# A change to a kernel

A Trainium2 kernel in Tile for eight cores. Each change is traced through the code before it is run; then its result is given, and at the end why.

## The inputs

From the reference program:

~~~python
D_MODEL = 1024
BATCH = 1
SEQ = 512
DEPTH = 2
GRID_W = 64
D_FF = 2816
N_AB = (DEPTH + 1) // 2
N_C = DEPTH // 2
D_POOL = D_MODEL // 2
POOL_WINDOWS = (2, 4, 8, 16)
N_POOL_GROUPS = len(POOL_WINDOWS)
POOL_GROUP = D_POOL // N_POOL_GROUPS
D_SSM = D_MODEL - D_POOL
SSM_GROUP = 16
N_SSM_GROUPS = D_SSM // SSM_GROUP
SSM_STATE = 64
N_HEADS = 16
HEAD_DIM = D_MODEL // N_HEADS
D_ATTN = N_HEADS * HEAD_DIM
MAX_KH = 8
KW = 16
RMS_EPS = 1e-6
DT_MIN = 1e-3
DT_MAX = 1e-1
A_RE_MAX = -1e-4
kernel_name = 'hybrid_pool_s5_natten_macaron'
F32 = jnp.float32
_first_inputs = setup_float32
_narrow_inputs = setup_float32
~~~

The reference program's inputs, by name, type and shape, before any split over the cores:

~~~text
x: bfloat16 [1, 512, 1024]
norm_g: bfloat16 [2, 6, 1024]
ffn_w_gate: bfloat16 [2, 2, 1024, 2816]
ffn_w_up: bfloat16 [2, 2, 1024, 2816]
ffn_w_down: bfloat16 [2, 2, 2816, 1024]
ab_w_in: bfloat16 [1, 1024, 1024]
pool_w: bfloat16 [1, 4, 128, 128]
pool_scale: bfloat16 [1, 512]
ssm_A_re: bfloat16 [1, 2, 32, 64]
ssm_A_im: bfloat16 [1, 2, 32, 64]
ssm_log_dt: bfloat16 [1, 2, 32]
ssm_B_re: bfloat16 [1, 2, 32, 64, 16]
ssm_B_im: bfloat16 [1, 2, 32, 64, 16]
ssm_C_re: bfloat16 [1, 2, 32, 16, 64]
ssm_C_im: bfloat16 [1, 2, 32, 16, 64]
ssm_D: bfloat16 [1, 512]
ssm_w_glu: bfloat16 [1, 512, 512]
ssm_b_glu: bfloat16 [1, 512]
ab_w_out: bfloat16 [1, 1024, 1024]
na_w_qkv: bfloat16 [1, 1024, 3072]
na_rpb: bfloat16 [1, 16, 15, 31]
na_w_out: bfloat16 [1, 1024, 1024]
~~~

## The kernel

This version passes the check below. Parts that the changes do not touch are left out, as marked.

~~~python
import math
import ml_dtypes
import numpy as np
import concourse.bass as bass
from concourse import mybir
BF = mybir.dt.bfloat16
F32 = mybir.dt.float32
I32 = mybir.dt.int32
ALU = mybir.AluOpType
ACTF = mybir.ActivationFunctionType
AX = mybir.AxisListType
RG = [list(range(8))]
EPS = 1e-6
D = 1024
FF = 352
KT = [(0, 128), (128, 128), (256, 96)]
BLOCKS = [(0, [0, 1]), (1, [0, 1, 2]), (2, [1, 2, 3]), (3, [2, 3])]
TWO_PI_HI = 6.28125
TWO_PI_LO = 2.0 * math.pi - 6.28125
_8 = ("core_a", "core_b", "hbm")
def input_shard_spec():
    return {
# ... lines 23 to 39 left out
    ident = np.eye(128, dtype=np.float32)
    rev = ident[::-1]
    masks = []
    for b, ws in BLOCKS:
# ... lines 44 to 68 left out
def kernel(tc, ins, outs):
    nc = tc.nc
    V, S, G, T = nc.vector, nc.scalar, nc.gpsimd, nc.tensor
# ... lines 72 to 77 left out
    with ExitStack() as es:
        W = es.enter_context(tc.sbuf_pool(name="wts", bufs=1))
        P1 = es.enter_context(tc.sbuf_pool(name="per", bufs=1))
        WK = es.enter_context(tc.sbuf_pool(name="wk", bufs=2))
        PS = es.enter_context(tc.psum_pool(name="ps", bufs=1))
        def ps_gu(dt=F32, shape=None):
            return PS.tile(shape or [128, 512], dt, name="gu", tag="gu", bufs=3)
        def ps_dn(dt=F32, shape=None):
            return PS.tile(shape or [128, 512], dt, name="dn", tag="dn", bufs=3)
        def ps_mx(dt=F32, shape=None):
            return PS.tile(shape or [128, 512], dt, name="mx", tag="mx", bufs=2)
        def warm(n, w=512, ps=None):
            b = ps or ps_dn()
            for i in range(n):
                T.matmul(b[:, 0:w], ones[:], busy[:, 0:w], start=True, stop=True)
        dma = nc.sync.dma_start
        flow, gate = [], [None]
        SYNC = mybir.DependencyInfo(mybir.DependencyClass.Sync, mybir.DependencyReason.DATA)
        def bulk(**kw):
            d = nc.sync.dma_start(**kw)
            if gate[0]:
                tc.add_manual_dep(d.ins, gate[0].ins.name, SYNC, reason="load pacing")
                gate[0] = None
            if len(flow) >= 2:
                tc.add_manual_dep(d.ins, flow[-2].ins.name, SYNC, reason="load pacing")
            flow.append(d)
# ... lines 104 to 106 left out
        xa = P1.tile([64, 1024], BF, name="xa", tag="s_G1")
        dma(out=xa[:], in_=ins["x"][0])
        sm = P1.tile([128, 320], BF, name="sm")
        nc.scalar.dma_start(out=sm[:], in_=small_d[:])
        ident, rev, iota = sm[:, 0:128], sm[:, 128:256], sm[:, 256:320]
        gn = P1.tile([96, 128], BF, name="gn")
        dma(out=gn[:], in_=ins["norm_g"][:].rearrange("l i (k p) -> (l i k) p", p=128))
        ones = P1.tile([128, 128], BF, name="ones")
        V.memset(ones[:], 1.0)
        busy = P1.tile([128, 512], BF, name="busy")
        G.memset(busy[:], 1.0)
        half = P1.tile([128, 64], BF, name="half")
        V.memset(half[:], 0.5)
        ecst = P1.tile([128, 32], F32, name="ecst")
        V.memset(ecst[:], D * EPS)
        ebc = P1.tile([1, 2, 32], BF, name="ebc")
        EB = [ebc, ebc]
        def eps_bf(e, o):
            G.tensor_copy(o[:, 0], e)
            G.tensor_tensor(o[:, 1], e, o[:, 0], ALU.subtract)
        eps_bf(ecst[0:1], ebc)
        mhalf = P1.tile([128, 1], F32, name="mhalf")
        G.memset(mhalf[:], -0.5)
        pr = P1.tile([32, 128], BF, name="pr")
        V.memset(pr[:], 0.0)
        zz = P1.tile([2, 512], BF, name="zz")
        V.memset(zz[:], 0.0)
        ldt_b = P1.tile([128, 8], BF, name="ldt_b")
        def load_rows():
            for j, nm in ((0, "ssm_A_re"), (8, "ssm_A_im")):
                for hh in range(2):
                    nc.sync.dma_start(out=pr[j:j + 8, 64 * hh:64 * hh + 64], in_=ins[nm][0].rearrange("d g p -> (d g) p"))
            nc.sync.dma_start(out=ldt_b[:], in_=ins["ssm_log_dt"][0].rearrange("d g -> (d g)").partition_broadcast(128))
        wg, wu, wd = [], [], []
        def load_ffn(n, dma=bulk, dma2=None):
            l, i = n // 2, n % 2
            g = W.tile([128, 8, FF], BF, name=f"wg{n}", tag=f"wg{n % 3}")
            u = W.tile([128, 8, FF], BF, name=f"wu{n}", tag=f"wu{n % 3}")
            d = W.tile([128, 3, D], BF, name=f"wd{n}", tag=f"wd{n % 3}")
            gs = ins["ffn_w_gate"][l, i].rearrange("(k p) f -> p k f", p=128)
            us = ins["ffn_w_up"][l, i].rearrange("(k p) f -> p k f", p=128)
            def chunk(k0, k1, dma2=None):
                dma(out=g[:, k0:k1], in_=gs[:, k0:k1])
                (dma2 or dma)(out=u[:, k0:k1], in_=us[:, k0:k1])
            def down(after=None):
                ds_ = ins["ffn_w_down"][l, i]
                xs = [dma(out=d[:, k], in_=ds_[k * 128:k * 128 + 128]) for k in range(2)]
                xs.append(dma(out=d[0:96, 2], in_=ds_[256:352]))
                for x in xs if after else ():
                    tc.add_manual_dep(x.ins, after.ins.name, SYNC, reason="load pacing")
            for k in range(0, 4 if dma2 else 8, 2):
                chunk(k, k + 2, dma2)
            def rest(after):
                x = nc.sync.dma_start(out=g[:, 4:8], in_=gs[:, 4:8])
                tc.add_manual_dep(x.ins, after.ins.name, SYNC, reason="load pacing")
                dma(out=u[:, 4:8], in_=us[:, 4:8])
# ... lines 163 to 169 left out
        bst = P1.tile([128, 8, 16], BF, name="bst")
        cn1 = P1.tile([128, 128], BF, name="cn1")
        pr2 = P1.tile([32, 128], BF, name="pr2")
        V.memset(pr2[:], 0.0)
        brow = P1.tile([128, 512], BF, name="brow")
        wip = W.tile([128, 8, 128], BF, name="wip")
        wz = W.tile([128, 8, 128], BF, name="wz")
        wgr = W.tile([128, 64], BF, name="wgr")
        band = W.tile([128, 4, 512], BF, name="band")
# ... lines 179 to 192 left out
        def load_mix0():
            wgl = W.tile([128, 8, 512], BF, name="wgl")
            for r0 in (0, 4):
                bulk(out=wgl[64:128, r0:r0 + 4], in_=ins["ssm_w_glu"][0][r0 * 64:r0 * 64 + 256].rearrange("(r p) n -> p r n", p=64))
            wo0 = W.tile([128, 8, D], BF, name="wo0")
            for r0 in range(0, 8, 2):
                for hh in range(2):
                    o = 512 * hh + r0 * 64
                    bulk(out=wo0[64 * hh:64 * hh + 64, r0:r0 + 2], in_=ins["ab_w_out"][0][o:o + 128].rearrange("(r p) n -> p r n", p=64))
            ld.update(wgl=wgl, wo0=wo0)
        def load_rpb():
            scr = nc.dram_tensor("rpb_scr", [2, 512], BF)
            dma(out=scr[:], in_=zz[:])
            dma(out=scr[:, 16:481], in_=ins["na_rpb"][0].rearrange("h a b -> h (a b)"))
            Tt = [P1.tile([128, 8, 48], BF, name=f"a_T{hh}") for hh in range(2)]
            for hh in range(2):
                base = scr[:]
                for r in range(8):
                    src = bass.AP(base.tensor, base.offset + hh * 512 + r * 31, [[1, 16], [31, 8], [1, 48]])
                    dma(out=Tt[hh][16 * r:16 * r + 16], in_=src)
            ld.update(Tt=Tt)
        def load_mask():
            mask = W.tile([128, 1280], BF, name="mask", tag="wip")
            bulk(out=mask[:], in_=mask_d[:])
            ld.update(mask=mask)
        def load_attn():
            wqkv = W.tile([128, 8, 3, 128], BF, name="wqkv", tag="wgl")
            for j in range(3):
                bulk(out=wqkv[:, :, j], in_=ins["na_w_qkv"][0][:, bass.ds(pid * 128 + 1024 * j, 128)].rearrange("(k p) f -> p k f", p=128))
            ld.update(wqkv=wqkv)
        def load_wo1():
            wo1 = W.tile([128, 8, D], BF, name="wo1")
            for r0 in range(0, 8):
                bulk(out=wo1[:, r0], in_=ins["na_w_out"][0][r0 * 128:r0 * 128 + 128])
            ld.update(wo1=wo1)
        gT = P1.tile([128, 96], F32, name="gT")
        gG = P1.tile([128, 88], F32, name="gG")
        h, AG_, RV, E2, HG = [None] * 2, [None] * 2, [None] * 2, [None] * 2, [None] * 2
        def gb(l, i, src=None):
            c0 = (l * 6 + i) * 8
            return (src or gT)[:, c0:c0 + 8].unsqueeze(2).to_broadcast([128, 8, 32])
        def wk(shape, dt, nm, bufs=2):
            return WK.tile(shape, dt, name=nm, tag=nm, bufs=bufs)
        def bro(y):
            return y[:].unsqueeze(1).to_broadcast([128, 8, 32])
# ... lines 238 to 250 left out
        def sumsq(sq, ss, e=None):
            if e is not None:
                for j in range(2):
                    T.matmul(ss, ones[0:1], e[0:1, j], start=(j == 0), stop=False)
            for k in range(8):
                T.matmul(ss, ones[:], sq[:, k, :], start=(k == 0 and e is None), stop=(k == 7))
            return ss
        def gather(a, src):
            out = WK.tile([128, 8, 8, 32], BF, name="ag", tag=f"ag{a}", bufs=1)
            o3 = out[:].rearrange("p r k t -> p r (k t)")
            with tc.collective(replica_groups=RG, shared_outs=[o3], sems=1, stream=("g", a)) as cc:
                (sem,) = cc.sems
                inc = cc.remote_dma_broadcast_einops(o3, src[:].rearrange("p k t -> p (k t)"), remote_sem=sem, repeat="R p f -> S p R f")
                cc.wait_inc(sem, inc, acquire=[o3])
            AG_[a] = out
            last_trigger[0] = cc.last_trigger
        def gather_r(a, src, stream="r"):
            out = WK.tile([128, 8, 32], F32, name="rv", tag=f"rv{a}", bufs=1)
            with tc.collective(replica_groups=RG, shared_outs=[out[:]], sems=1, stream=stream) as cc:
                (sem,) = cc.sems
                inc = cc.remote_dma_broadcast_einops(out[:], src, remote_sem=sem, repeat="R p f -> S p R f")
                cc.wait_inc(sem, inc, acquire=[out[:]])
            RV[a] = out
            last_r[0] = cc.last_trigger
        def all_to_all(send, out, stream):
            with tc.collective(replica_groups=RG, shared_outs=[out], sems=1, stream=stream) as cc:
                (sem,) = cc.sems
                inc = cc.remote_dma_broadcast_einops(out, send, remote_sem=sem, rearrange="R p S f -> S p R f")
                cc.wait_inc(sem, inc, acquire=[out])
            last_trigger[0] = cc.last_trigger
        class Chain:
            fast = False
            def __init__(self, a, l, i, nl=None, ni=None, bank=None):
                self.bank = bank
                self.a, self.l, self.i, self.nl, self.ni = a, l, i, nl, ni
                self.e = ecst
                self.f = []
                self.sq = wk([128, 8, 32], BF, "sq", 3)
                self.tG = wk([128, 8, 32], F32, "tG")
                self.tB = wk([128, 8, 32], F32, "tB")
            def take(self, f, k0=0, k1=8):
                ks = slice(k0, k1)
                S.activation(self.sq[:, ks], f, ACTF.Square)
                self.f.append((ks, f))
                if self.ni is not None:
                    V.tensor_tensor(self.tB[:, ks], f, gb(self.l, self.i, gG)[:, ks], ALU.mult)
                if k0 == 0 and k1 < 8:
                    V.tensor_tensor(self.tG[:, ks], f, gb(self.l, self.i)[:, ks], ALU.mult)
                    self.f.pop()
            def one(self):
                self.sum()
                self.one_a1()
                self.one_a2()
                self.one_b()
            def sum(self):
                eb = None
                if self.fast:
                    eb = EB[self.a] if self.e is not ecst else ebc
                self.ss = sumsq(self.sq, self.bank[:, 256:288], eb)
            def one_a1(self):
                x = self.ss
                if not self.fast:
                    x = wk([128, 32], F32, "xx", 4)
                    V.tensor_tensor(x[:], self.ss, self.e[:], ALU.add)
                self.r = bro(rsq(x))
            def one_a2(self):
                a, r = self.a, self.r
                V.tensor_tensor(self.tB[:], self.tB[:], r, ALU.mult)
                hg = WK.tile([128, 8, 32], BF, name="hn", tag=f"hn{a}", bufs=2)
                self.hg = V.tensor_tensor(hg[:], HG[a][:], self.tB[:], ALU.add)
                gather(a, hg)
            def one_b1(self):
                a = self.a
                for ks, f in self.f:
                    V.tensor_tensor(self.tG[:, ks], f, gb(self.l, self.i)[:, ks], ALU.mult)
                V.tensor_tensor(self.tG[:], self.tG[:], self.r, ALU.mult)
                V.tensor_tensor(h[a][:], h[a][:], self.tG[:], ALU.add)
            def one_b(self):
                self.one_b1()
                self.square()
            def square(self):
                self.sq2 = wk([128, 8, 32], BF, "sq", 3)
                S.activation(self.sq2[:], h[self.a][:], ACTF.Square)
            def two(self):
                a = self.a
                ss = sumsq(self.sq2, self.bank[:, 288:320], ebc if self.fast else None)
                if not self.fast:
                    x = wk([128, 32], F32, "xx", 4)
                    V.tensor_scalar(x[:], ss, D * EPS, None, ALU.add)
                    ss = x[:]
                gather_r(a, rsq(ss)[:])
                E2[a] = wk([128, 32], F32, f"e2{a}")
                V.tensor_scalar(E2[a][:], ss, 144.0 * EPS, None, ALU.mult)
                EB[a] = wk([1, 2, 32], BF, f"eb{a}")
                eps_bf(E2[a][0:1], EB[a])
                n = self.nl * 6 + self.ni + 2
                if n < 12:
                    HG[a] = WK.tile([128, 8, 32], F32, name="hgf", tag=f"hgf{a}", bufs=1)
                    V.tensor_tensor(HG[a][:], h[a][:], gb(0, n), ALU.mult)
        def two64(sq2, ss, n):
# ... lines 351 to 356 left out
            for a in range(2):
# ... lines 358 to 361 left out
                if n < 12:
                    HG[a] = WK.tile([128, 8, 32], F32, name="hgf", tag=f"hgf{a}", bufs=1)
                    V.tensor_tensor(HG[a][:], h[a][:], gb(0, n), ALU.mult)
        class Ffn:
            def __init__(self, n, a):
                self.n, self.a = n, a
                self.act = WK.tile([128, 3, 256], BF, name="act", tag=f"act{a}", bufs=1)
                self.rec = []
                self.ag = AG_[a]
            def gu_k_outer(self):
                gs = [ps_gu() for _ in KT]
                for ks in (range(0, 4), range(4, 8)):
                    order = [(k, kt) for k in ks for kt in range(3)]
                    if ks[0]:
                        order = [(k, kt) for kt in range(3) for k in ks]
                    for k, kt in order:
                        f0, fn = KT[kt]
                        for j, w in enumerate((wg[self.n], wu[self.n])):
                            T.matmul(gs[kt][0:fn, j * 256:(j + 1) * 256], w[:, k, f0:f0 + fn], self.ag[:, :, k, :], start=(k == 0 and j == 0), stop=(k == 7 and j == 1))
                for kt in range(3):
                    self.glu(kt, gs[kt])
            def gu(self, kt):
                g = self.gu_mm(kt, 0)
                self.gu_mm(kt, 1, g)
                self.glu(kt, g)
            def gu_mm(self, kt, j, gu=None):
                n, ag = self.n, self.ag
                f0, fn = KT[kt]
                gu = gu or ps_gu()
                w = (wg[n], wu[n])[j]
                for k in range(8):
                    T.matmul(gu[0:fn, j * 256:(j + 1) * 256], w[:, k, f0:f0 + fn], ag[:, :, k, :], start=(k == 0), stop=(k == 7))
                return gu
            def glu(self, kt, gu):
                self.glu_a(kt, gu)
                self.glu_b(kt, gu)
            def glu_a(self, kt, gu):
                f0, fn = KT[kt]
                gr = wk([128, 256], BF, "gr", 2)
                V.tensor_tensor(gr[0:fn], gu[0:fn, 0:256], RV[self.a][0:fn].rearrange("p r t -> p (r t)"), ALU.mult)
                self.sg = wk([128, 256], BF, "sg", 2)
                S.activation(self.sg[0:fn], gr[0:fn], ACTF.Silu)
            def glu_b(self, kt, gu):
                f0, fn = KT[kt]
                V.tensor_tensor(self.act[0:fn, kt], self.sg[0:fn], gu[0:fn, 256:512], ALU.mult)
            def dn_mm(self, bank, q, kts):
                for kt in kts:
                    f0, fn = KT[kt]
                    for e in range(2):
                        dt = 2 * q + e
                        T.matmul(bank[:, e * 256:(e + 1) * 256], wd[self.n][0:fn, kt, dt * 128:(dt + 1) * 128], self.act[0:fn, kt], start=(kt == 0 and e == 0), stop=(kt == 2 and e == 1))
            def dn_out(self, bank, q):
                p, o = q // 2, 2 * (q % 2)
                if o == 0:
                    self.send = WK.tile([128, 8, 4, 32], BF, name="send", tag=f"send{p}", bufs=1)
                src = bank[:].rearrange("p (e s t) -> p e s t", e=2, s=8)
                dst = self.send[:, :, o:o + 2, :].rearrange("p s e t -> p e s t")
                self.sent = S.activation(dst, src, ACTF.Copy)
                if o:
                    rec = WK.tile([128, 8, 128], BF, name="rec", tag=f"rec{self.a}{p}", bufs=1)
                    all_to_all(self.send[:].rearrange("p s k t -> p s (k t)"), rec[:], ("a", self.a, p))
                    self.rec.append(rec)
            def dn(self, mid=lambda: None):
                bs = [ps_dn() for _ in range(3)]
                for q in range(3):
                    self.dn_mm(bs[q], q, (0, 1))
                for q in range(3):
                    self.dn_mm(bs[q], q, (2,))
                    self.dn_out(bs[q], q)
                mid()
                b3 = ps_dn()
                self.dn_mm(b3, 3, (0, 1, 2))
                self.dn_out(b3, 3)
            def chain(self, l, i, nl=None, ni=None):
                self.c = Chain(self.a, l, i, nl, ni)
                self.c.e = E2[self.a]
                return self.c
            def idsum(self, split=False):
# ... lines 440 to 442 left out
                for p in range(2):
                    if p and split:
                        fs[1] = ps_mx()
                    dst = fs[1][:, 0:128] if fs[1] is not None else bank[:, p * 128:p * 128 + 128]
                    for r in range(8):
                        T.matmul(dst, ident, self.rec[p][:, r, :], start=(r == 0), stop=(r == 7))
                    if split:
                        self.c.take((bank[:, 0:128] if p == 0 else dst).rearrange("p (k t) -> p k t", t=32), p * 4, p * 4 + 4)
# ... lines 451 to 453 left out
        def ssm_pre():
            prp = ps_mx(BF, [128, 32])
            T.transpose(prp[:], pr[:], ident[0:32, 0:32])
            prT = P1.tile([128, 32], F32, name="prT")
            V.tensor_copy(prT[:], prp[:])
            are_b, aim_b = prT[:, 0:8], prT[:, 8:16]
            iof = P1.tile([128, 64], F32, name="iof")
            V.tensor_copy(iof[:], iota)
            yield
            def t8(nm):
                return P1.tile([128, 8], F32, name=nm)
            def TT(*args):
                G.tensor_tensor(*args)
            def TS(*args):
                G.tensor_scalar(*args)
            dt_, ar, th, are = t8("s_dt"), t8("s_ar"), t8("s_th"), t8("s_are")
            S.activation(dt_[:], ldt_b[:], ACTF.Exp)
            mk = P1.tile([128, 9, 8], F32, name="s_mk")
            ak = P1.tile([128, 2, 72], F32, name="s_ak")
# ... lines 473 to 475 left out
            TT(mk[:], ar[:].unsqueeze(1).to_broadcast([128, 9, 8]), kb, ALU.mult)
            S.activation(mk[:], mk[:], ACTF.Exp)
            TT(th[:], aim_b, dt_[:], ALU.mult)
            def wrap(x, shape, parts, TT=TT, TS=TS):
                n = P1.tile(shape, I32, name="wn", tag="wn%d" % shape[-1])
                m = P1.tile(shape, F32, name="wm", tag="r2" if shape[-1] == 512 else "wm%d" % shape[-1])
                TS(n[:], x, 1.0 / (2 * math.pi), None, ALU.mult)
                for c in parts:
                    TS(m[:], n[:], c, None, ALU.mult)
                    TT(x, x, m[:], ALU.subtract)
# ... lines 486 to 491 left out
            IN = 0.99999
            def sincos(t, TS=TS):
                S.activation(t[:, 1], t[:, 0], ACTF.Sin, scale=0.5)
                S.activation(t[:, 1], t[:, 1], ACTF.Square)
                S.activation(t[:, 0], t[:, 0], ACTF.Sin, scale=IN)
                TS(t[:, 1], t[:, 1], -2.0, 1.0, ALU.mult, ALU.add)
            TT(de[:], are[:], are[:], ALU.mult)
            TT(q1[:], aim_b, aim_b, ALU.mult)
            TT(de[:], de[:], q1[:], ALU.add)
            V.reciprocal(de[:], de[:])
            yield
            sincos(ak)
            d0 = P1.tile([128, 8, 64], F32, name="s_d0")
            S.activation(d0[:], mk[:, 8].unsqueeze(2).to_broadcast([128, 8, 64]), ACTF.Copy)
            G.memset(d0[:, :, 0:1], 0.0)
            sel1 = P1.tile([128, 4, 240], BF, name="sel1")
            sel2 = P1.tile([128, 8, 176], BF, name="sel2")
            yield
            tab = P1.tile([128, 2, 512], F32, name="s_tab")
            V.tensor_tensor(tab[:, 0].rearrange("p (g c) -> p g c", c=64), phi[:].unsqueeze(2).to_broadcast([128, 8, 64]),
                            iof[:].unsqueeze(1).to_broadcast([128, 8, 64]), ALU.mult)
            wrap(tab[:, 0], [128, 512], (2 * math.pi,), V.tensor_tensor, V.tensor_scalar)
            L = P1.tile([128, 2, 9, 8], F32, name="s_L")
# ... lines 515 to 526 left out
            bsw = P1.tile([128, 8, 16], BF, name="bsw")
            S.activation(bsw[0:64], bst[64:128], ACTF.Copy, scale=-1.0)
            S.activation(bsw[64:128], bst[0:64], ACTF.Copy)
            bb1 = P1.tile([128, 8, 16], F32, name="s_bb1")
            bb2 = P1.tile([128, 8, 16], F32, name="s_bb2")
            tt = P1.tile([128, 8, 16], F32, name="s_tt")
# ... lines 533 to 540 left out
            Ca = P1.tile([128, 8, 16], BF, name="s_Ca")
            Cb = P1.tile([128, 8, 16], BF, name="s_Cb")
            sh = [128, 4, 8, 16]
            u1 = WK.tile(sh, F32, name="u1", tag="u1", bufs=1)
            u2 = P1.tile(sh, F32, name="u2", tag="u2")
            def lam(x, lo, reverse, gs):
                v = x[:, lo:lo + 8, gs]
                if reverse:
                    v = v[:, ::-1]
                return v.rearrange("p k g -> p g k").unsqueeze(3).to_broadcast(sh)
            def bc(x, gs):
                return x[:, gs].unsqueeze(2).to_broadcast(sh)
            brev, bm1, bm2 = [], [], []
            for d in range(2):
                gs = slice(4 * d, 4 * d + 4)
                B = P1.tile([128, 4, 15, 16], BF, name=f"s_Br{d}")
                j0 = 0 if d == 0 else 7
# ... lines 558 to 562 left out
            G.memset(sel1[:], 0.0)
            G.tensor_copy(sel1[:, :, 112:128], ident[:, 64:128].rearrange("p (g h) -> p g h", h=16))
            G.memset(sel2[:], 0.0)
            G.tensor_copy(sel2[:, :, 112:128], ident.rearrange("p (t h) -> p t h", h=16))
            cps = ps_mx(F32, [128, 2, 128])
            T.matmul(cps[:, 0, :], cn1[:], ident, start=True, stop=True)
            T.matmul(cps[0:64, 1, :], cn1[:, 64:128], ident, start=True, stop=True)
            T.matmul(cps[64:128, 1, :], cn1[:, 0:64], ident, start=True, stop=True)
            V.tensor_copy(Ca[0:64], cps[0:64, 0].rearrange("p (g h) -> p g h", h=16))
            V.tensor_scalar(Ca[64:128], cps[64:128, 0].rearrange("p (g h) -> p g h", h=16), -1.0, None, ALU.mult)
            V.tensor_scalar(Cb[:], cps[:, 1].rearrange("p (g h) -> p g h", h=16), -1.0, None, ALU.mult)
            G1 = P1.tile([128, 8, 8, 16], BF, name="s_G1")
            G2 = P1.tile([128, 8, 8, 16], BF, name="s_G2")
            v1 = P1.tile(sh, F32, name="v1", tag="r1")
            v2 = P1.tile(sh, F32, name="v2", tag="r2")
            def g_one(E, out, A_, B_, op, d, t1, t2):
                gs = slice(4 * d, 4 * d + 4)
                E.tensor_tensor(t1[:], bc(A_, gs), lam(Lre, 1, d == 1, gs), ALU.mult)
                E.tensor_tensor(t2[:], bc(B_, gs), lam(Lim, 1, d == 1, gs), ALU.mult)
                E.tensor_tensor(out[:, gs], t1[:], t2[:], op)
            g1f = lambda d: g_one(G, G1, Ca, Cb, ALU.add, d, u1, u2)
            g2f = lambda E, d: g_one(E, G2, Cb, Ca, ALU.subtract, d, *((u1, u2) if E is G else (v1, v2)))
            tcat.update(g1f=g1f, g2f=g2f, sel1=sel1)
            yield
            tpw = ps_mx(BF, [128, 8, 128])
            for k in range(8):
                T.transpose(tpw[:, k, :], wip[:, k, :], ident)
            wipT = P1.tile([128, 8, 128], BF, name="wipT", tag="r1")
            S.activation(wipT[:], tpw[:], ACTF.Copy)
            yield
            wps = ps_mx()
            for k in range(8):
                T.matmul(wps[:, k * 64:(k + 1) * 64], wipT[:, k, :], wgr[:], start=True, stop=True)
            S.activation(wz[:, :, 0:64], wps[:].rearrange("p (k d) -> p k d", k=8), ACTF.Copy)
            prp = ps_mx(BF, [128, 32])
            T.transpose(prp[:], pr2[:], ident[0:32, 0:32])
            prU = P1.tile([128, 32], F32, name="prU")
            V.tensor_copy(prU[:], prp[:])
            drf, psf = prU[:, 4:8], prU[0:64, 8:9]
            yield
            tps = []
            for d, B in enumerate(brev):
                j0 = 0 if d == 0 else 7
                tp = ps_gu(BF, [128, 4, 128])
                for g in range(4):
                    T.transpose(tp[:, g, :], B[:, g, j0:j0 + 8].rearrange("p k h -> p (k h)"), ident)
                tps.append(tp)
            M = P1.tile([128, 4, 128], BF, name="s_M")
            mp = ps_gu(F32, [128, 4, 128])
# ... lines 612 to 615 left out
            for d, tp in enumerate(tps):
                b1 = P1.tile([128, 4, 128], BF, name=f"s_bm1{d}")
                b2 = P1.tile([128, 4, 128], BF, name=f"s_bm2{d}")
                S.activation(b1[:], tp[:], ACTF.Copy)
                S.activation(b2[:, :, 0:64], tp[:, :, 64:128], ACTF.Copy)
                S.activation(b2[:, :, 64:128], tp[:, :, 0:64], ACTF.Copy, scale=-1.0)
                bm1.append(b1), bm2.append(b2)
            yield
            for g in range(4):
                V.scalar_tensor_tensor(M[:, g], ident, drf[:, g:g + 1], mp[:, g], ALU.mult, ALU.add)
            sincos(tab, V.tensor_scalar)
            tcat.update(sel1=sel1, sel2=sel2, psf=psf, tab=tab, d0=d0, bm1=bm1, bm2=bm2, G1=G1, G2=G2, M=M)
            yield
        zt = P1.tile([128, 8, 2, 32], BF, name="zt")
        zmark = [None]
        def zproj(a):
            zp = ps_dn()
            for k in range(8):
                T.matmul(zp[:, 0:256], wz[:, k, :], AG_[a][:, :, k, :], start=(k == 0), stop=(k == 7))
            zmark[0] = V.tensor_tensor(zt[:, :, a, :], zp[:, 0:256].rearrange("p (r t) -> p r t", r=8), RV[a][:], ALU.mult)
        us = P1.tile([128, 4, 64], BF, name="us", tag="us")
        def up_half(a):
            up = ps_dn()
            zc = zt[:, :, a, :].rearrange("p r (c t) -> p t r c", t=8)
            for g in range(4):
                for t in range(8):
                    T.matmul(up[:, g * 32:(g + 1) * 32], tcat["sel1"][:, g, 112 - 16 * t:240 - 16 * t], zc[:, t], start=(t == 0), stop=(t == 7))
            V.tensor_copy(us[:].rearrange("p g (r a c) -> p g r a c", r=8, a=2)[:, :, :, a], up[:, 0:128].rearrange("p (g r c) -> p g r c", g=4, r=8))
        def mixer0():
# ... lines 645 to 648 left out
            for d in range(2):
                xp, xs = ps_gu(), ps_dn()
                for g in range(4):
                    col = slice(g * 64, (g + 1) * 64)
                    rhs = us[:, g, :] if d == 0 else us[:, g, ::-1]
                    T.matmul(xp[:, col], c["bm1"][d][:, g, :], rhs, start=True, stop=True)
                    T.matmul(xs[:, col], c["bm2"][d][:, g, :], rhs, start=True, stop=True)
                xps.append((xp, xs))
            tq = ps_mx(BF, [128, 4, 128])
            for j in range(4):
                T.transpose(tq[:, j, :], zf[:, j * 128:(j + 1) * 128], ident)
            qT = P1.tile([128, 4, 128], BF, name="qT")
            S.activation(qT[:], tq[:], ACTF.Copy)
# ... lines 662 to 667 left out
            yg = P1.tile([128, 512], BF, name="yg")
            S.activation(yg[0:64], pp[0:64], ACTF.Copy, scale=c["psf"])
            warm(1)
            r1 = P1.tile([128, 512], F32, name="r1", tag="r1")
            r2 = P1.tile([128, 512], F32, name="r2", tag="r2")
            p1 = P1.tile([128, 8, 64], BF, name="p1", tag="p1")
            p2 = P1.tile([128, 8, 64], BF, name="p2", tag="p2")
            for d in range(2):
                xp, xs = xps[d]
                if d:
                    warm(6)
                co = slice(256 * d, 256 * d + 256)
                gd = slice(4 * d, 4 * d + 4)
                ctab, stab = c["tab"][:, 1, co], c["tab"][:, 0, co]
                V.tensor_tensor(r1[:, co], xp[:, 0:256], ctab, ALU.mult)
# ... lines 683 to 685 left out
                E = G if d == 0 else V
                E.tensor_tensor(p2[:, gd].rearrange("p g c -> p (g c)"), r2[:, co], stab, ALU.mult)
                V.tensor_tensor(p1[:, gd].rearrange("p g c -> p (g c)"), r2[:, co], ctab, ALU.mult)
                for g in range(4):
                    o = g * 64
                    for G_, p_ in ((c["G1"], p1), (c["G2"], p2)):
                        w_ = G_[:, 4 * d + g].rearrange("p t h -> p (t h)")
                        last = d == 1 and g == 3 and p_ is p2
                        if d == 0:
                            T.matmul(yp[:, o + 1:o + 64], w_, p_[:, g, 0:63], start=False, stop=last)
                        else:
                            T.matmul(yp[:, o:o + 63], w_, p_[:, 4 + g, 0:63][:, ::-1], start=False, stop=last)
            ye = P1.tile([128, 4, 64], BF, name="ye")
# ... lines 699 to 710 left out
            yr = P1.tile([128, 8, 64], BF, name="yr")
            all_to_all(yg[:].rearrange("p (s t) -> p s t", s=8), yr[:], "m")
            warm(10)
            gl = ps_mx()
            for m in range(4):
                T.matmul(gl[:, m * 64:(m + 1) * 64], brow[64:65, m * 128:(m + 1) * 128], half[64:65], start=True, stop=False)
                for r in range(8):
                    T.matmul(gl[:, m * 64:(m + 1) * 64], ld["wgl"][64:128, r, m * 128:(m + 1) * 128], yr[64:128, r, :], start=False, stop=(r == 7))
            warm(3)
            tg = P1.tile([128, 4, 2, 64], BF, name="tg", tag="tg")
            yh = [P1.tile([128, 8, 32], BF, name=f"yh{a}", tag=("zt", "qT")[a]) for a in range(2)]
# ... lines 722 to 731 left out
        def post_mixer(w, src, l):
            mps = [ps_mx() for _ in range(2)]
            cs = []
            for a in range(2):
                cs.append(Chain(a, l, 3, l, 4, (ps_gu, ps_dn)[a]()))
            def proj(a, d0, d1):
                for dt in range(d0, d1):
                    for r in range(8):
                        T.matmul(mps[a][:, dt * 32:(dt + 1) * 32], w[:, r, dt * 128:(dt + 1) * 128], src(r, a), start=(r == 0), stop=(r == 7))
            cs[0].fast = cs[1].fast = True
            fb = ps_gu()
            f1 = mps[1][:, 0:256].rearrange("p (k t) -> p k t", t=32)
# ... lines 744 to 773 left out
        def attn_mask(hh):
            m = P1.tile([128, 10, 8, 16], BF, name=f"a_m{hh}", tag="s_tab" if hh == 0 else "wn512")
            nb = 0
            for b, ws in BLOCKS:
                n = len(ws)
                lo = 16 * (ws[0] - b + 1)
                G.tensor_tensor(m[:, nb:nb + n], ld["Tt"][hh][:, :, lo:lo + 16 * n].rearrange("p i (w k) -> p w i k", k=16),
                                ld["mask"][:, nb * 128:(nb + n) * 128].rearrange("p (w i k) -> p w i k", w=n, i=8), ALU.add)
                nb += n
            acat["tm"].append(m)
        def attn_zero():
            qz = [P1.tile([128, 4, 8, 16], BF, name=f"a_q{i}", tag=f"s_bm1{i}") for i in range(2)]
            vz = [P1.tile([128, 4, 128], BF, name=f"a_v{i}", tag=f"s_bm2{i}") for i in range(2)]
            for t in qz + vz:
                G.memset(t[:], 0.0)
            acat.update(qz=qz, vz=vz)
        kT = P1.tile([128, 2, 4, 8, 16], BF, name="a_k", tag="zt2")
        def qkv_mm(a, mid=lambda: None):
            ag = AG_[a]
            qk = ps_gu()
            for j in range(2):
                for k in range(8):
                    T.matmul(qk[:, j * 256:(j + 1) * 256], ld["wqkv"][:, k, j], ag[:, :, k, :], start=(k == 0), stop=(k == 7))
            mid()
            vp = ps_gu()
            for k in range(8):
                T.matmul(vp[:, 0:256], ld["wqkv"][:, k, 2], ag[:, :, k, :], start=(k == 0), stop=(k == 7))
            return qk, vp
        def qkv(a, mm=None):
            qz, vz = acat["qz"], acat["vz"]
            ag = AG_[a]
            rv = RV[a][:].rearrange("p r (w c) -> p w r c", w=2)
# ... lines 806 to 811 left out
            for hh in range(2):
                hs = slice(64 * hh, 64 * hh + 64)
                S.activation(qz[hh][hs, 2 * a:2 * a + 2], kT[hs, 0, 2 * a:2 * a + 2], ACTF.Copy, scale=0.125)
            vq = ps_mx(BF, [128, 2, 128])
            for w in range(2):
                T.transpose(vq[:, w, :], vt[:, w].rearrange("p r c -> p (r c)"), ident)
            for hh in range(2):
                hs = slice(64 * hh, 64 * hh + 64)
                S.activation(vz[hh][:, 2 * a:2 * a + 2, hs], vq[:, :, hs], ACTF.Copy)
        def attention():
            qz, vz, tm = acat["qz"], acat["vz"], acat["tm"]
            os_ = [P1.tile([128, 8, 32], BF, name=f"a_os{a}", tag=("yg", "zt")[a]) for a in range(2)]
            orv = [P1.tile([128, 8, 32], BF, name=f"a_or{a}", tag=("yr", "qT")[a]) for a in range(2)]
            items, nb = [], 0
            for b, ws in BLOCKS:
                items += [(b, ws, nb, hh) for hh in range(2)]
                nb += len(ws)
            st = [{} for _ in items]
            ops = {}
            def score(i):
                b, ws, nb, hh = items[i]
                n = len(ws)
                sp = ps_gu()
                T.matmul(sp[:, 0:n * 128], rev, tm[hh][:, nb:nb + n].rearrange("p w i k -> p (w i k)"), start=True, stop=False)
                T.matmul(sp[:, 0:n * 128], qz[hh][:, b].rearrange("p r c -> p (r c)"), kT[:, 1, ws[0]:ws[0] + n].rearrange("p w r c -> p (w r c)"), start=False, stop=True)
                mx = wk([128, 1], F32, "a_mx", 3)
                V.tensor_reduce(mx[:], sp[:, 0:n * 128], AX.X, ALU.max, negate=True)
                st[i].update(sp=sp, mx=mx)
            def expo(i):
                n = len(items[i][1])
                pe = wk([128, 384], BF, "a_p", 3)
                sm_ = wk([128, 1], F32, "a_s", 3)
                S.activation(pe[:, 0:n * 128], st[i]["sp"][:, 0:n * 128], ACTF.Exp, bias=st[i]["mx"][:], accum_out=sm_[:])
                st[i].update(pe=pe, sm=sm_)
            def diag(i):
                V.reciprocal(st[i]["sm"][:], st[i]["sm"][:])
                st[i]["dg"] = wk([128, 128], BF, "a_d", 3)
                V.tensor_scalar(st[i]["dg"][:], ident, st[i]["sm"][:], None, ALU.mult)
            def flip(i):
                n = len(items[i][1])
                tp = ps_dn()
                for j in range(n):
                    T.matmul(tp[:, j * 128:(j + 1) * 128], st[i]["pe"][:, j * 128:(j + 1) * 128], st[i]["dg"][:], start=True, stop=True)
                pt = wk([128, 384], BF, "a_pt", 3)
                S.activation(pt[:, 0:n * 128], tp[:, 0:n * 128], ACTF.Copy)
                st[i]["pt"] = pt
            def value(i):
                b, ws, nb, hh = items[i]
                n = len(ws)
                if hh == 0:
                    ops[b] = ps_mx() if b else ps_dn()
                op = ops[b]
                for j in range(n):
                    T.matmul(op[:, 0:128], vz[hh][:, ws[j], :], st[i]["pt"][:, j * 128:(j + 1) * 128], start=(hh == 0 and j == 0), stop=(hh == 1 and j == n - 1))
                if hh == 1:
                    a, o = b // 2, 16 * (b % 2)
                    V.tensor_copy(os_[a][:, :, o:o + 16], op[:, 0:128].rearrange("p (r c) -> p r c", c=16))
                    if o:
                        all_to_all(os_[a][:], orv[a][:], ("m", "n")[a])
            for i in range(2):
                score(i)
                expo(i)
            yield
            diag(0)
            diag(1)
            yield
            flip(0)
            flip(1)
            yield
            value(0)
            value(1)
            yield
            for i in range(2, len(items) + 3):
                if 4 <= i < 10:
                    diag(i - 2)
                if i < 8:
                    score(i)
                if 4 <= i < 10:
                    flip(i - 2)
                if i < 8:
                    expo(i)
                if i >= 5:
                    value(i - 3)
            acat["orv"] = orv
            yield
        def start():
            xps = ps_gu(BF, [128, 8, 64])
            for k in range(8):
                T.transpose(xps[:, k, :], xa[:, k * 128:(k + 1) * 128], ident[0:64, 0:64])
            gps = ps_mx(BF, [128, 96])
            T.transpose(gps[:], gn[:], ident[0:96, 0:96])
            V.tensor_scalar(gT[:], gps[:], 12.0, None, ALU.mult)
            warm(3)
            hg = []
            for a in range(2):
                t = WK.tile([128, 8, 32], BF, name="hn", tag=f"hn{a}", bufs=2)
# ... lines 908 to 910 left out
            for a in range(2):
                h[a] = P1.tile([128, 8, 32], F32, name=f"h{a}")
# ... lines 913 to 918 left out
            sq2 = P1.tile([128, 8, 64], BF, name="sq64b", tag="p2")
            for a in range(2):
                S.activation(sq2[:, :, 32 * a:32 * a + 32], h[a][:], ACTF.Square)
            warm(2)
            two64(sq2, ps_dn()[:, 64:128], 2)
            ld["down"](rlast[0])
            load_small()
# ... lines 926 to 928 left out
            warm(3)
            next(sp_)
        def weave(f, kt, c):
            c.ffn.idsum()
            g = f.gu_mm(kt, 0)
            c.sum()
            f.gu_mm(kt, 1, g)
            c.one_a1()
            f.glu_a(kt, g)
            c.one_a2()
            f.glu_b(kt, g)
            c.one_b()
        def ffn_pair(n, post, pending=None, mid=lambda j: None, c2=None):
            f0 = Ffn(n, 0)
            two = lambda: None
            if n == 0:
                f0.gu_k_outer()
                next(sp_)
                table(ACTF.Silu)
                warm(8)
# ... lines 949 to 978 left out
        def table(fn):
            d = wk([1, 1], F32, "dum", 2)
            S.activation(d[:], ecst[0:1, 0:1], fn)
        def finish_pending(c):
            c.ffn.idsum(split=True)
            c.one()
            if c.ni is not None:
                c.two()
        ov = outs[0][0].rearrange("(r a t) d -> a t r d", r=8, a=2)
        class Last:
            def __init__(self, ffn, l, i):
                self.ffn, self.a, self.l, self.i = ffn, ffn.a, l, i
                self.e = E2[ffn.a]
            def pre(self):
                hh = h[self.a]
                self.hi = wk([128, 8, 32], BF, "sq", 3)
                self.lo = P1.tile([128, 8, 32], BF, name="hlo", tag=f"p{self.a + 1}")
                S.activation(self.hi[:], hh[:], ACTF.Copy)
                V.tensor_tensor(self.lo[:], hh[:], self.hi[:], ALU.subtract)
                e32 = wk([128, 4, 32], F32, "e32", 1)
                V.scalar_tensor_tensor(e32[:], self.e[:].unsqueeze(1).to_broadcast([128, 4, 32]), 9.0 / 64.0, ident.rearrange("p (j t) -> p j t", j=4), ALU.mult, ALU.mult)
                self.et = wk([128, 1], F32, "et", 2)
                V.tensor_reduce(self.et[:], e32[:].rearrange("p j t -> p (j t)"), AX.X, ALU.add)
            def turn_h(self):
                self.hT = P1.tile([128, 256], F32, name="hT", tag="s_tab" if self.a == 0 else "r1")
                ps = ps_mx()
                for k in range(8):
                    o = ps[32 * (k // 2):32 * (k // 2) + 32, (k % 2) * 128:(k % 2 + 1) * 128]
                    T.matmul(o, self.hi[:, k, :], ident, start=True, stop=False)
                    T.matmul(o, self.lo[:, k, :], ident, start=False, stop=True)
                S.activation(self.hT[:], ps[:, 0:256], ACTF.Copy)
            def take(self, f, k0=0, k1=8):
                ks = slice(k0, k1)
                if k0 == 0:
                    self.sq = wk([128, 8, 32], BF, "sq", 3)
                    self.tg = P1.tile([128, 8, 32], BF, name="tgl", tag="us")
                S.activation(self.sq[:, ks], f, ACTF.Square)
                V.tensor_tensor(self.tg[:, ks], f, gb(self.l, self.i)[:, ks], ALU.mult)
            def turn(self):
                ss = self.bank[:, 256:258]
                tp = ps_gu()
                for q in range(2):
                    for j in range(4):
                        for k in range(4 * q, 4 * q + 4):
                            T.matmul(ss[32 * j:32 * j + 32, q:q + 1], self.sq[:, k, :], ones[:, 0:1], start=(k == 4 * q), stop=(k == 4 * q + 3))
                    for k in range(4 * q, 4 * q + 4):
                        T.matmul(tp[32 * (k // 2):32 * (k // 2) + 32, (k % 2) * 128:(k % 2 + 1) * 128], self.tg[:, k, :], ident, start=True, stop=True)
                x = wk([128, 1], F32, "xl", 2)
                V.scalar_tensor_tensor(x[:], ss[:, 0:1], 9.0 / 64.0, self.et[:], ALU.mult, ALU.add)
# ... lines 1028 to 1030 left out
                self.fo = WK.tile([128, 256], BF, name="fo", tag=f"u{self.a + 1}", bufs=1)
                V.scalar_tensor_tensor(self.fo[:], tp[:, 0:256], r[:], self.hT[:], ALU.mult, ALU.add)
            def send(self):
                a = self.a
                fin = W.tile([128, 8, 256], BF, name=f"fin{a}", tag=f"wo{a}")
                for ps in ([slice(0, 128)], [slice(0, 64), slice(64, 128)])[a]:
                    with tc.collective(replica_groups=RG, shared_outs=[fin[ps]], sems=1, stream=("r" if ps.start else "g", a)) as cc:
                        (sem,) = cc.sems
# ... lines 1039 to 1045 left out
        def ffn_last(n, c2):
# ... lines 1047 to 1057 left out
            def mid():
                l0.turn_h()
                l1.turn_h()
# ... lines 1061 to 1070 left out
            for j in range(4):
                d = dma(out=ov[0][:, :, j * 256:(j + 1) * 256], in_=l0.fin[32 * j:32 * j + 32])
                if j == 0:
                    tc.add_manual_dep(d.ins, f1.sent.ins.name, SYNC, reason="store after the exchange")
            warm(3)
            f1.idsum(split=True)
            l1.turn()
            l1.send()
        ENG = {mybir.EngineType.PE, mybir.EngineType.DVE, mybir.EngineType.Activation}
        with tc.manual_schedule(engines=ENG):
            sp_ = ssm_pre()
            start()
            next(sp_)
            table(ACTF.Silu)
            def mid0(j):
                next(sp_)
                if j == 1:
                    with tc.issue_after(last_trigger[0].ins):
                        tcat["g1f"](0)
            c0, c1 = ffn_pair(0, (0, 1, 0, 2), mid=mid0)
            with tc.issue_after(last_trigger[0].ins):
                tcat["g1f"](1)
            next(sp_)
            zproj(0)
            c1.ffn.idsum(split=True)
            c1.fast = True
            c1.one()
            up_half(0)
            with tc.issue_after(last_trigger[0].ins):
                tcat["g2f"](G, 1)
            next(sp_)
            warm(3)
            c1.two()
            with tc.issue_after(last_r[0].ins):
                tcat["g2f"](G, 0)
            next(sp_)
            table(ACTF.Gelu_apprx_tanh)
            warm(5)
# ... lines 1109 to 1118 left out
            c0, c1 = ffn_pair(2, (1, 1, 1, 2), pending=c1)
            table(ACTF.Exp)
            qkv(0)
            c1.ffn.idsum(split=True)
            c1.fast = True
            c1.sum()
            c1.one_a1()
            c1.one_a2()
            c1.one_b()
            at = attention()
            next(at)
            warm(7)
            next(at)
            warm(5)
            c1.two()
            next(at)
            mm = qkv_mm(1, lambda: next(at))
            qkv(1, mm)
            next(at)
            table(ACTF.Silu)
            c2 = post_mixer(ld["wo1"], lambda r, a: acat["orv"][a][:, r, :], 1)
            ffn_last(3, c2)
~~~

## The check

Each version is built for the chip and then run in the instruction-level simulator with its race detector on. The run must end, and the outputs must be finite and agree with the reference within bounds. A version can fail by a data race, a semaphore race, a deadlock, NaN or inf, wrong values, a read of memory that it has not written, or a refusal by the build. The simulator fills memory that was never written with NaN and refuses most reads of bytes that still belong to an earlier tile. Tile gives a tile its slot at its first write; tiles of one tag take their slots in the order in which the code first writes them, while other ready work may be reordered; a deadlock over slots is found when the kernel is built.

## Change 1, to the kernel above

~~~diff
--- before.py
+++ after.py
@@ -784,8 +784,10 @@
         def attn_zero():
             qz = [P1.tile([128, 4, 8, 16], BF, name=f"a_q{i}", tag=f"s_bm1{i}") for i in range(2)]
             vz = [P1.tile([128, 4, 128], BF, name=f"a_v{i}", tag=f"s_bm2{i}") for i in range(2)]
-            for t in qz + vz:
+            for t in qz:
                 G.memset(t[:], 0.0)
+            for t in vz:
+                G.memset(t[:], 1.0)
             acat.update(qz=qz, vz=vz)
         kT = P1.tile([128, 2, 4, 8, 16], BF, name="a_k", tag="zt2")
         def qkv_mm(a, mid=lambda: None):
@@ -840,18 +842,13 @@
             def expo(i):
                 n = len(items[i][1])
                 pe = wk([128, 384], BF, "a_p", 3)
-                sm_ = wk([128, 1], F32, "a_s", 3)
-                S.activation(pe[:, 0:n * 128], st[i]["sp"][:, 0:n * 128], ACTF.Exp, bias=st[i]["mx"][:], accum_out=sm_[:])
-                st[i].update(pe=pe, sm=sm_)
-            def diag(i):
-                V.reciprocal(st[i]["sm"][:], st[i]["sm"][:])
-                st[i]["dg"] = wk([128, 128], BF, "a_d", 3)
-                V.tensor_scalar(st[i]["dg"][:], ident, st[i]["sm"][:], None, ALU.mult)
+                S.activation(pe[:, 0:n * 128], st[i]["sp"][:, 0:n * 128], ACTF.Exp, bias=st[i]["mx"][:])
+                st[i].update(pe=pe)
             def flip(i):
                 n = len(items[i][1])
-                tp = ps_dn()
+                tp = ps_dn(BF)
                 for j in range(n):
-                    T.matmul(tp[:, j * 128:(j + 1) * 128], st[i]["pe"][:, j * 128:(j + 1) * 128], st[i]["dg"][:], start=True, stop=True)
+                    T.transpose(tp[:, j * 128:(j + 1) * 128], st[i]["pe"][:, j * 128:(j + 1) * 128], ident)
                 pt = wk([128, 384], BF, "a_pt", 3)
                 S.activation(pt[:, 0:n * 128], tp[:, 0:n * 128], ACTF.Copy)
                 st[i]["pt"] = pt
@@ -860,20 +857,17 @@
                 n = len(ws)
                 if hh == 0:
                     ops[b] = ps_mx() if b else ps_dn()
-                op = ops[b]
+                op = ops[b][:, 128 * hh:128 * hh + 128]
                 for j in range(n):
-                    T.matmul(op[:, 0:128], vz[hh][:, ws[j], :], st[i]["pt"][:, j * 128:(j + 1) * 128], start=(hh == 0 and j == 0), stop=(hh == 1 and j == n - 1))
-                if hh == 1:
-                    a, o = b // 2, 16 * (b % 2)
-                    V.tensor_copy(os_[a][:, :, o:o + 16], op[:, 0:128].rearrange("p (r c) -> p r c", c=16))
-                    if o:
-                        all_to_all(os_[a][:], orv[a][:], ("m", "n")[a])
+                    T.matmul(op, vz[hh][:, ws[j], :], st[i]["pt"][:, j * 128:(j + 1) * 128], start=(j == 0), stop=(j == n - 1))
+                a, o = b // 2, 16 * (b % 2)
+                u, d = slice(64 * hh, 64 * hh + 64), slice(64 - 64 * hh, 128 - 64 * hh)
+                V.tensor_tensor(os_[a][u, :, o:o + 16], op[u].rearrange("p (r c) -> p r c", c=16), op[d].rearrange("p (r c) -> p r c", c=16), ALU.divide)
+                if hh == 1 and o:
+                    all_to_all(os_[a][:], orv[a][:], ("m", "n")[a])
             for i in range(2):
                 score(i)
                 expo(i)
-            yield
-            diag(0)
-            diag(1)
             yield
             flip(0)
             flip(1)
@@ -882,14 +876,12 @@
             value(1)
             yield
             for i in range(2, len(items) + 3):
-                if 4 <= i < 10:
-                    diag(i - 2)
                 if i < 8:
                     score(i)
+                if i < 8:
+                    expo(i)
                 if 4 <= i < 10:
                     flip(i - 2)
-                if i < 8:
-                    expo(i)
                 if i >= 5:
                     value(i - 3)
             acat["orv"] = orv
@@ -1128,7 +1120,6 @@
             at = attention()
             next(at)
             warm(7)
-            next(at)
             warm(5)
             c1.two()
             next(at)
~~~

### Trace

1. The hunks, in order.
 - `attn_zero`: `qz` is still cleared to 0.0, while `vz` (BF, tags `s_bm20`, `s_bm21`) is now filled with 1.0.
 - `expo`: drops `accum_out`, and with it tile `a_s`. `diag` is removed with tile `a_d`.
 - `flip`: bank `dn` becomes BF, and the matmul by `dg` becomes `T.transpose` by `ident`.
 - `value`: `op` is columns 128·hh to 128·hh+127 of `ops[b]`, with one accumulation group per hh. The copy becomes a divide of `op[u]` by `op[d]` into `os_[a][u]`.
 - `attention`: one `yield` and the `diag` calls go, and `expo(i)` moves ahead of `flip(i-2)`.
 - Caller: one `next(at)` goes.

2. Does the fill of ones give the right denominators? `qkv` writes `vz[hh][:, 2 * a:2 * a + 2, hs]`, so for hh=0 columns 0-63 hold v and columns 64-127 stay 1.0. For hh=1 the halves are swapped. The matmul result has one partition per `vz` column. With hh=0, partitions 0-63 carry sum(p·v) and 64-127 carry sum(p). `u` is 0:64 and `d` is 64:128. With hh=1, `u` is 64:128 and `d` is `slice(0, 64)`. Each of the 64 partitions in `d` holds the same sum for a query column, so the quotient is the normalised attention output. `qz` needs its zeros and keeps them. Windows 0,1 come from `qkv(0)` and 2,3 from `qkv(1)`. The arithmetic is right.

3. Does anything still read the removed `sm` or `dg`? Their only printed readers were `diag` and the old `flip`. The activation in `expo` keeps `bias=st[i]["mx"][:]`, and `mx` is written by the reduce in `score(i)`. The exponentials are at most 1 up to rounding. Each row includes a value near 1, so the sum in fp32 is far from zero. No denominator vanishes by arithmetic.

4. Is the transpose legal? `pe` is BF, `ident` is BF `sm[:, 0:128]`, and the output is now BF, so the output has the input's dtype as the Trainium skill's PSUM page requires of a transpose. For n=3 the outputs are columns 0-127, 128-255 and 256-383: even unit-step runs starting on 4-byte boundaries, so every pair is an aligned word. Nothing accumulates, so the clearing of the bank's bits by each transpose costs no data. A BF [128,512] tile takes 1 KiB and is padded to its 2 KiB bank. The tag `dn` keeps three slots. This is closed.

5. Do the two groups in one bank destroy each other? For b=0, `value(0)` issues j=0 with start and j=1 with stop into columns 0-127. `value(1)` then starts in columns 128-255. Its start clears the has_written bits of the whole bank but not the data. The hh=0 group has issued all its matmuls by then, and TensorE matmuls complete in program order. For b=1, `value(2)` has three matmuls and `value(3)` three. For b=3, `value(6)` and `value(7)` have two each. No group is reopened. The VectorE read of hh=0 and the TensorE write of hh=1 share a bank, and Tile serialises a same-bank pair within a tile. No collision follows.

6. Do the slots close in the new order? At i=2 `expo(2)` takes the third `a_p` slot. At i=3 `expo(3)` reuses the slot of item 0, already flipped. At i=4 `expo(4)` reuses item 1's slot, also flipped, and then `flip(2)` runs. At i=5 `expo(5)` reuses item 2's slot, flipped at i=4. At i=7 `expo(7)` reuses item 4's slot, flipped at i=6. At i=9 only `flip(7)` and `value(6)` run, and at i=10 only `value(7)`. `a_pt`: `flip(3)` reuses the slot of item 0, whose value has run. `a_mx` with three slots: item i-3 was read by `expo(i-3)`. In `mx`, `ops[3]` takes the slot of `ops[1]`, whose last read is in `value(3)` at i=6, before `value(6)` at i=9. On the ordered queues PE runs score(i), flip(i-2), value(i-3), ACT runs expo(i), copy(i-2), and each waits only for work already issued. No cycle appears.

7. Do generator steps and callers still agree? `attention` yields after the scores, after the flips, after the values and at the end: four. The callers are the first `next(at)`, the one after `c1.two()`, the one inside `qkv_mm(1, ...)` and the one after `qkv(1, mm)`: four. The scores 2 to 7 still follow `qkv(1, mm)`. The generator neither runs out nor runs early.

8. Is `os_` whole before it is sent? For a=0, b=0 fills columns 0-15 in both partition halves, b=1 fills 16-31, and the exchange is issued after b=1, hh=1. For a=1 the same holds with b=2 and b=3. All 128 partitions and 32 columns are written.

9. Are the divide's operands legal? The line is `V.tensor_tensor(os_[a][u, :, o:o + 16], op[u]..., op[d]..., ALU.divide)`. `op` is a slice of `ops[b]`, which is `ps_mx()` or `ps_dn()`; both come from `PS`, a `psum_pool`. On the first trip, b=0, hh=0, the first input is `dn` bank partitions 0-63, columns 0-127, and the second is partitions 64-127 of the same bank. Both tensor inputs are therefore in PSUM. The other seven trips have the same form: hh=1 swaps the halves, and b≥1 uses a `mx` bank.

10. Does a rule cover that? The Trainium skill's PSUM page states that a VectorE instruction may take at most one tensor input from PSUM, and that the chip reads the second as zeros without an error. Pointer scalars are exempt, but `op[d]` is a full [64, 8, 16] tensor operand. The MATCH pairs exempted there do not apply. No line copies either half to SBUF first. The differing start partitions, 0 and 64, add nothing: the printed hang rule concerns two SBUF inputs. If such an instruction were accepted and behaved like the chip, every quotient would divide by zero and yield inf, which then passes through `all_to_all` and `post_mixer`.

11. Weighing. Steps 2 to 8 close: the ones column, transposes, groups, slots and yields agree. Step 9 does not: all eight divides take two PSUM tensor inputs, on every schedule. An operand rule of this kind is met first when the instruction is built, so a refusal is forecast. Should the build let it through, inf from a zero denominator is next. Whether the builder makes this exact check is not printed, which leaves some doubt.

Verdict before the run: the build refuses it (chance of passing: 17 in 100).

### Result

The version was refused by the build.

~~~text
AssertionError: tensor_tensor: in0 and in1 cannot both be in PSUM; an instruction reads at most one non-scalar input from PSUM (copy one to SBUF first)
~~~

## Trying a fix

Steps 9 and 10 already found this fault: the message's `in0` and `in1` are `op[u]` and `op[d]`, both slices of `ops[b]`. A repair can bring the denominators into SBUF, aligned with `u`; inverting them on the way lets a multiply finish the quotient.

~~~diff
--- before.py
+++ after.py
@@ -863,5 +863,7 @@
                 a, o = b // 2, 16 * (b % 2)
                 u, d = slice(64 * hh, 64 * hh + 64), slice(64 - 64 * hh, 128 - 64 * hh)
-                V.tensor_tensor(os_[a][u, :, o:o + 16], op[u].rearrange("p (r c) -> p r c", c=16), op[d].rearrange("p (r c) -> p r c", c=16), ALU.divide)
+                rd = wk([128, 128], F32, "a_rd", 1)
+                V.reciprocal(rd[u], op[d])
+                V.tensor_tensor(os_[a][u, :, o:o + 16], op[u].rearrange("p (r c) -> p r c", c=16), rd[u].rearrange("p (r c) -> p r c", c=16), ALU.mult)
                 if hh == 1 and o:
                     all_to_all(os_[a][:], orv[a][:], ("m", "n")[a])
~~~

Each VectorE instruction now has one PSUM input, and the multiply's operands share start partition 64·hh. The 512 bytes per partition of `a_rd` are less than the 768 of the removed `a_d`. Its single slot is written and read on VectorE in program order, so no slot cycle arises. The reciprocal moves data by 64 partitions, as the `bsw` copies do on ScalarE. A fault hidden behind the refusal, in the transposes or the reordered steps, is the main remaining risk. Chance of passing: 83 in 100.

The patched version passed the check.

The pass confirms that the refusal is gone and that the transposes, groups and reordered steps behind it hold in the check; the patched version was not run on a chip. The patch cures the fault and keeps the ones column and the late normalisation. It gives up the single divide for a reciprocal and a multiply. No other printed place needs mending.

## Why change 1 failed

The deciding rule is that a VectorE instruction takes at most one tensor input from PSUM; it comes from the builder's assertion, and the Trainium skill's PSUM page states the same limit for the chip. Before the change the row sums were inverted in SBUF and folded into `dg`, so `value` needed only a `tensor_copy` with one PSUM input.

The trace in hindsight. The forecast was right. Steps 9 and 10 decided it, and they hold: both operands were traced to `PS`, and the limit was set against them. Step 11 left open whether the builder makes "this exact check"; the message settles that it does. The inf named in steps 10 and 11 as a fallback was not run. The patched version keeps the fill of ones, the transposes, the shared bank and the new order, which supports the closings of steps 2 to 8 in the simulator. Step 2 cites the writes of `vz` in `qkv`, which are printed, but the call of `attn_zero`, which must come before them, is in left-out lines; step 7 rests on printed `yield` and `next(at)` lines.

To carry over. When a VectorE instruction other than the exempted MATCH pairs takes two tensor inputs, trace both to their pools; if both are PSUM tensors, one must first go to SBUF. A `[P, 1]` scalar operand does not count.
